# A change to a kernel

A Trainium2 kernel in Tile for eight cores. Each change is traced through the code before it is run; then its result is given, and at the end why.

## The inputs

From the reference program:

~~~python
D_MODEL = 2048
BATCH = 1
SEQ = 256
DEPTH = 1
ATTN_HEADS = 16
ATTN_HEAD_DIM = 128
ATTN_W = ATTN_HEADS * ATTN_HEAD_DIM
SSM_HEADS = 32
SSM_HEAD_DIM = 64
SSM_W = SSM_HEADS * SSM_HEAD_DIM
MIX_W = ATTN_W + SSM_W
SSM_GROUPS = 8
SSM_HEADS_PER_GROUP = SSM_HEADS // SSM_GROUPS
SSM_STATE = 128
CONV_WIDTH = 5
CONV_DIM = SSM_W + 2 * SSM_GROUPS * SSM_STATE
CHUNK = 128
IN_W = 3 * ATTN_W + SSM_W + CONV_DIM + 2 * SSM_HEADS
DILATED_PATTERNS = ((128, 1), (512, 4), (2048, 16))
BLK = 64
NUM_BUCKETS = 32
MAX_DISTANCE = 1024
NEG_INF = -1e30
D_FF = 4 * D_MODEL
EPS = 1e-6
kernel_name = "hybrid_dilated_attn_ssd_block"
_drawn_inputs = setup_float32
def setup_float32(seed: int = 0) -> dict:
    key = jax.random.key(0)
    ks = jax.random.split(key, 20)
    f32 = jnp.float32
    nrm = lambda k, shape, s: jax.random.normal(k, shape, f32) * s
    dt0 = jnp.exp(jax.random.uniform(ks[8], (DEPTH, 2, SSM_HEADS), f32,
                                     math.log(1e-3), math.log(1e-1)))
    return {
        "x": nrm(ks[0], (BATCH, SEQ, D_MODEL), 1.0),
        "norm_mix_g": 1.0 + nrm(ks[1], (DEPTH, D_MODEL), 0.02),
        "w_in": nrm(ks[2], (DEPTH, D_MODEL, IN_W), D_MODEL ** -0.5),
        "q_norm_g": 1.0 + nrm(ks[3], (DEPTH, ATTN_HEAD_DIM), 0.02),
        "k_norm_g": 1.0 + nrm(ks[4], (DEPTH, ATTN_HEAD_DIM), 0.02),
        "rel_bias": nrm(ks[5], (NUM_BUCKETS, ATTN_HEADS), 0.5),
        "conv_w": nrm(ks[6], (DEPTH, CONV_WIDTH, CONV_DIM), CONV_WIDTH ** -0.5),
        "conv_b": nrm(ks[7], (DEPTH, CONV_DIM), 0.01),
        "dt_bias": dt0 + jnp.log(-jnp.expm1(-dt0)),
        "a_log": jnp.log(jax.random.uniform(ks[9], (DEPTH, 2, SSM_HEADS), f32, 1.0, 16.0)),
        "d_skip": 1.0 + nrm(ks[10], (DEPTH, SSM_HEADS), 0.1),
        "ssd_norm_g": 1.0 + nrm(ks[11], (DEPTH, SSM_W), 0.02),
        "w_out": nrm(ks[12], (DEPTH, MIX_W, D_MODEL), MIX_W ** -0.5),
        "norm_mlp_g": 1.0 + nrm(ks[13], (DEPTH, D_MODEL), 0.02),
        "w_up": nrm(ks[14], (DEPTH, D_MODEL, D_FF), D_MODEL ** -0.5),
        "w_down": nrm(ks[15], (DEPTH, D_FF, D_MODEL), D_FF ** -0.5),
    }
def setup_float32(seed=0):
    import zlib
    import numpy as np
    out = dict(_drawn_inputs(seed))
    spreads = {}
    factors = {'norm_mix_g': 2.921,
     'q_norm_g': 8.0,
     'k_norm_g': 8.0,
     'conv_b': 5.512,
     'ssd_norm_g': 4.533,
     'norm_mlp_g': 3.404}
    for name, (base, spread) in spreads.items():
        noise = np.random.default_rng([zlib.crc32(name.encode()), seed]).standard_normal(out[name].shape)
        drawn = base * np.exp(spread * noise) if base else spread * noise
        out[name] = __import__('jax').numpy.asarray(drawn.astype(out[name].dtype))
    for name, factor in factors.items():
        out[name] = (out[name] * factor).astype(out[name].dtype)
    return out
def setup_inputs():
    return {k: jnp.asarray(v).astype(jnp.bfloat16) for k, v in setup_float32(0).items()}
~~~

## The kernel

This version passes the check below.

~~~python
import math
import numpy as np
import ml_dtypes
import concourse.bass as bass
import concourse.tile as tile
from concourse.masks import make_identity
from concourse import mybir
BF = mybir.dt.bfloat16
F32 = mybir.dt.float32
AL = mybir.AluOpType
AF = mybir.ActivationFunctionType
AX = mybir.AxisListType
FR = mybir.dt.float32r
F16 = mybir.dt.float16
EPS = 1e-6
GROUPS = [list(range(8))]
def input_shard_spec():
    c = ("core_a", "core_b", "hbm")
    return {
        "rel_bias": (None, c),
        "dt_bias": (None, None, c),
        "a_log": (None, None, c),
        "d_skip": (None, c),
        "ssd_norm_g": (None, c),
        "norm_mlp_g": (None, c),
        "w_out": (None, None, c),
        "w_up": (None, None, c),
        "w_down": (None, None, c),
    }
def _consts():
    d = np.arange(512) - 255
    nb, max_exact = 16, 8
    n = np.abs(d)
    nf = np.maximum(n, 1).astype(np.float32)
    large = max_exact + (np.log(nf / np.float32(max_exact)) / np.float32(math.log(1024 / max_exact))
                         * np.float32(nb - max_exact)).astype(np.int32)
    large = np.minimum(large, nb - 1)
    bucket = (d > 0) * nb + np.where(n < max_exact, n, large)
    onehot = (np.arange(32)[:, None] == bucket[None, :]).astype(np.float32)
    mult = (n <= 64).astype(np.int64) + (d % 4 == 0) + (d % 16 == 0)
    logc = np.where(mult > 0, np.log(np.maximum(mult, 1)), -1e30).astype(np.float32)
    hi = logc.astype(ml_dtypes.bfloat16).astype(np.float32)
    lo_ = np.where(mult > 0, logc - hi, 0.0)
    onehot = np.concatenate([onehot, hi[None], lo_[None]]).astype(ml_dtypes.bfloat16)
    return onehot
def kernel(tc, ins, outs):
    nc = tc.nc
    onehot_np = _consts()
    onehot_d = nc.inline_tensor(onehot_np, name="conehot")
    x, w_in = ins["x"], ins["w_in"]
    out = outs[0]
    with (
        tc.sbuf_pool(name="sb", bufs=1) as sb,
        tc.psum_pool(name="ps", bufs=8) as pp,
        tc.tile_pool(name="dr", bufs=1, space=bass.MemoryType.DRAM) as dr,
        tc.manual_schedule(engines={mybir.EngineType.PE}),
    ):
        def ps(name, dt=F32):
            return pp.tile([128, 512] if dt == F32 else [128, 1024], dt, name=name, tag="ps")
        def rsqrt(o, i, bias=0.0):
            nc.scalar.activation(o, i, AF.Ln, bias=bias)
            return nc.scalar.activation(o, o, AF.Exp, scale=-0.5)
        def dep(cls, inst, deps):
            for d in deps:
                tc.add_manual_dep(inst.ins, d.ins.name,
                                  mybir.DependencyInfo(cls, mybir.DependencyReason.DATA), reason="order")
            return inst
        def after(inst, *deps):
            return dep(mybir.DependencyClass.Sync, inst, deps)
        def behind(inst, *deps):
            return dep(mybir.DependencyClass.NoSync, inst, deps)
        nc.scalar.preload_act_table_set("natural_log_exp_and_others")
        eps = sb.tile([128, 1], F32, name="eps")
        nc.vector.memset(eps[:], EPS)
        warm = sb.tile([128, 128], BF, name="warm", tag="ysq")
        nc.vector.memset(warm[:], 0.0)
        xt = sb.tile([128, 2, 2048], BF, name="xt", tag="xt")
        def xload(q, g):
            q.dma_start(out=xt[:, :, g * 512:(g + 1) * 512],
                        in_=x[0, :, g * 512:(g + 1) * 512].rearrange("(t p) c -> p t c", p=128))
        xload(nc.sync, 0)
        grow = sb.tile([16, 128], BF, name="grow")
        nc.scalar.dma_start(out=grow[:], in_=ins["norm_mix_g"][0, :].rearrange("(r c) -> r c", c=128))
        xload(nc.scalar, 1)
        identt = sb.tile([128, 128], BF, name="identt")
        make_identity(nc, identt[:])
        ident = identt[:]
        revt = sb.tile([128, 128], BF, name="revt")
        rev = revt[:]
        relb = sb.tile([34, 2], BF, name="relb")
        nc.vector.memset(relb[32:34, :], 1.0)
        nc.scalar.dma_start(out=relb[0:32, :], in_=ins["rel_bias"][:, :])
        onehot = sb.tile([34, 512], BF, name="onehot", tag="oh")
        nc.scalar.dma_start(out=onehot[:], in_=onehot_d[:, :])
        pid = nc.sync.partition_id()
        pidg = nc.gpsimd.partition_id()
        wqk = sb.tile([128, 2, 16, 256], BF, name="wqk", tag="wqk")
        wq, wk = wqk[:, 0], wqk[:, 1]
        wct = sb.tile([128, 16, 512], BF, name="wc", tag="wc")
        wc = wct[:]
        wB = sb.tile([128, 2, 16, 256], BF, name="wB", tag="wB")
        wv, wz = wB[:, 0], wB[:, 1]
        wdt = sb.tile([128, 16, 64], BF, name="wdt")
        def wload(dst, start, n, i, kk=8):
            nc.sync.dma_start(
                out=dst[:, i * kk:(i + 1) * kk, :],
                in_=w_in[0, i * kk * 128:(i + 1) * kk * 128, bass.ds(start, n)].rearrange("(k p) c -> p k c", p=128))
        Q0, K0 = pid * 256, pid * 256 + 2048
        wload(wq, Q0, 256, 0, 4)
        wload(wk, K0, 256, 0, 4)
        wload(wq, Q0, 256, 1, 4)
        xload(nc.sync, 2)
        wload(wk, K0, 256, 1, 4)
        xload(nc.sync, 3)
        wload(wq, Q0, 256, 2, 4)
        wload(wq, Q0, 256, 3, 4)
        wload(wk, K0, 256, 1)
        for i in range(2):
            wload(wc[:, :, 0:256], pid * 256 + 8192, 256, i)
        nc.sync.dma_start(out=wdt[:, :, 0:36],
                          in_=w_in[0, :, bass.ds(pid * 4 + 12288, 36)].rearrange("(k p) c -> p k c", p=128))
        for i in range(2):
            wload(wc[:, :, 256:384], pid * 128 + 10240, 128, i)
        for i in range(2):
            wload(wc[:, :, 384:512], pid * 128 + 11264, 128, i)
        crow = sb.tile([24, 128], BF, name="crow")
        for c in range(4):
            off = [0, 128, 2048, 3072][c]
            step = 256 if c < 2 else 128
            nc.gpsimd.dma_start(out=crow[c * 5:5 + c * 5, :],
                                in_=ins["conv_w"][0, :, bass.ds(pidg * step + off, 128)])
        cb_w = ins["conv_b"]
        nc.gpsimd.dma_start(out=crow[20:22, :], in_=cb_w[0, bass.ds(pidg * 256, 256)].rearrange("(r c) -> r c", c=128))
        nc.gpsimd.dma_start(out=crow[22:23, :], in_=cb_w[0:1, bass.ds(pidg * 128 + 2048, 128)])
        nc.gpsimd.dma_start(out=crow[23:24, :], in_=cb_w[0:1, bass.ds(pidg * 128 + 3072, 128)])
        dtb = sb.tile([128, 8], BF, name="dtb")
        nc.gpsimd.dma_start(out=dtb[:], in_=ins["dt_bias"][0:1].rearrange("o d h -> o (d h)").to_broadcast([128, 8]))
        alog = sb.tile([128, 8], BF, name="alog")
        nc.gpsimd.dma_start(out=alog[:], in_=ins["a_log"][0:1].rearrange("o d h -> o (d h)").to_broadcast([128, 8]))
        prow = sb.tile([6, 128], BF, name="prow")
        nc.gpsimd.dma_start(out=prow[4:5, :], in_=ins["q_norm_g"][:, :])
        nc.gpsimd.dma_start(out=prow[5:6, :], in_=ins["k_norm_g"][:, :])
        cst = sb.tile([128, 384], BF, name="cst")
        U, ones, L_ = [cst[:, i * 128:(i + 1) * 128] for i in range(3)]
        nc.gpsimd.memset(cst[:], 1.0)
        nc.gpsimd.memset(rev, 0.0)
        for o, cm, base, op, fill, st in ((U, -1, 0, AL.is_ge, 0.0, 1), (L_, 1, 0, AL.is_ge, 0.0, -1), (rev, 1, -127, AL.not_equal, 1.0, 1)):
            nc.gpsimd.affine_select(out=o, in_=o, compare_op=op, fill=fill, base=base, pattern=[[st, 128]], channel_multiplier=cm)
        o256 = sb.tile([128, 128], BF, name="o256")
        nc.vector.memset(o256[:], 1.0 / 256.0)
        onesr = sb.tile([128, 128], FR, name="onesr")
        nc.gpsimd.tensor_scalar(onesr[:], o256[:], 256.0, None, AL.mult)
        xp = sb.tile([128, 4, 260], BF, name="xp")
        nc.vector.memset(xp[:, :, 0:2], 0.0)
        nc.vector.memset(xp[:, :, 258:260], 0.0)
        wm_ps = ps("wm_ps")
        for i in range(6):
            nc.tensor.matmul(wm_ps[:], lhsT=warm[:], rhs=warm[:, 0:1].to_broadcast([128, 512]), start=True, stop=True)
        gT = sb.tile([128, 16], F32, name="gT")
        def gtr():
            gT_ps = ps("gT_ps", BF)
            nc.tensor.transpose(gT_ps[:, 0:16], grow[:], ident[0:16, 0:16])
            nc.vector.tensor_copy(gT[:], gT_ps[:, 0:16])
        hT = sb.tile([128, 16, 256], BF, name="hT")
        ha = hv = None
        def xtr(kg):
            nonlocal ha, hv
            if kg == 0:
                gtr()
            tp = [ps(f"xT{kg}{e}", BF) for e in range(2)]
            for j in range(4):
                k = kg * 4 + j
                for t in range(2):
                    o = (j // 2) * 256 + t * 128
                    nc.tensor.transpose(tp[j % 2][:, o:o + 128], xt[:, t, k * 128:(k + 1) * 128], ident)
            for j in range(4):
                k = kg * 4 + j
                src = tp[j % 2][:, (j // 2) * 256:(j // 2) * 256 + 256]
                if j % 2 == 0:
                    hv = nc.vector.tensor_scalar(hT[:, k, :], src, gT[:, k:k + 1], None, AL.mult)
                else:
                    ha = nc.scalar.activation(hT[:, k, :], src, AF.Copy, scale=gT[:, k:k + 1])
        q_ps, k_ps = ps("q_ps"), ps("k_ps")
        def qkproj(o, w, k0, n=4):
            for k in range(k0, k0 + n):
                for t in range(2):
                    nc.tensor.matmul(o[:, t * 256:(t + 1) * 256], lhsT=hT[:, k, t * 128:(t + 1) * 128], rhs=w[:, k, :],
                                     start=(k == 0 and t == 0), stop=(k == 15 and t == 1))
        xtr(0)
        for i in range(2):
            nc.tensor.matmul(wm_ps[:, 0:256], lhsT=warm[:], rhs=warm[:, 0:1].to_broadcast([128, 256]), start=True, stop=True)
        qkproj(q_ps, wq, 0)
        xtr(1)
        qkproj(k_ps, wk, 0)
        qkproj(q_ps, wq, 4)
        xtr(2)
        qkproj(k_ps, wk, 4)
        xtr(3)
        rb_ps = ps("rb_ps")
        nc.tensor.matmul(rb_ps[0:2, :], lhsT=relb[:], rhs=onehot[:], start=True, stop=True)
        rbt = sb.tile([2, 2, 512], BF, name="rbt", tag="zt")
        cT_ps = ps("cT_ps", BF)
        nc.tensor.transpose(cT_ps[:, 0:24], crow[:], ident[0:24, 0:24])
        cT = sb.tile([128, 24], F32, name="cT")
        qkproj(q_ps, wq, 8, 8)
        revs = sb.tile([128, 64], BF, name="revs")
        for i in range(2):
            pr = slice(i * 64, i * 64 + 64)
            nc.gpsimd.tensor_copy(revs[pr, :], rev[pr, 64 - i * 64:128 - i * 64])
        identf = sb.tile([128, 128], F16, name="identf")
        nc.gpsimd.tensor_copy(identf[:], ident)
        nc.sync.dma_start(out=prow[0:2, :], in_=ins["norm_mlp_g"][0, :].rearrange("(r c) -> r c", c=128))
        nc.sync.dma_start(out=prow[2:4, :], in_=ins["ssd_norm_g"][0, :].rearrange("(r c) -> r c", c=128))
        dsk = sb.tile([128, 4], BF, name="dsk")
        nc.sync.dma_start(out=dsk[:], in_=ins["d_skip"][0:1, :].to_broadcast([128, 4]))
        for i in range(2):
            wload(wz, pid * 256 + 6144, 256, i)
        for i in range(2):
            wload(wv, pid * 256 + 4096, 256, i)
        wo = sb.tile([128, 32, 256], BF, name="wo")
        for i in (2, 3, 0, 1):
            nc.sync.dma_start(out=wo[:, i * 8:(i + 1) * 8, :],
                              in_=ins["w_out"][0, i * 1024:(i + 1) * 1024, :].rearrange("(k p) c -> p k c", p=128))
        wu0 = sb.tile([128, 8, 1024], BF, name="wu0")
        wuc = [wu0]
        wus = ins["w_up"][0].rearrange("(r c p) n -> c p r n", c=2, p=128)
        def load_up(c, i, n=2, o=0):
            return nc.sync.dma_start(out=wuc[c][:, i * 2 + o:i * 2 + o + n, :], in_=wus[c, :, i * 2 + o:i * 2 + o + n, :])
        uplate = [lambda: load_up(0, 3), lambda: load_up(1, 0, 1), lambda: load_up(1, 0, 1, 1)] + [lambda i=i: load_up(1, i) for i in range(1, 4)]
        junk = sb.tile([128, 2, 2048], BF, name="junk", tag="M")
        ssx = sb.tile([128, 2], F32, name="ssx")
        behind(nc.scalar.activation(junk[:, 0], xt[:, 0, :], AF.Square, accum_out=ssx[:, 0:1]), ha)
        behind(nc.vector.scalar_tensor_tensor(junk[:, 1], xt[:, 1, :], 1.0, xt[:, 1, :], AL.mult, AL.mult, accum_out=ssx[:, 1:2]), hv)
        ms1 = sb.tile([128, 2], F32, name="ms1")
        nc.vector.tensor_scalar(ms1[:], ssx[:], 1.0 / 2048.0, EPS, AL.mult, AL.add)
        s1 = sb.tile([128, 2], F32, name="s1")
        rsqrt(s1[:], ms1[:])
        em1 = sb.tile([128, 2], F32, name="em1")
        nc.vector.tensor_scalar(em1[:], ms1[:], EPS, None, AL.mult)
        dg = sb.tile([128, 2, 128], FR, name="dg")
        for t in range(2):
            dgl = nc.vector.tensor_scalar(dg[:, t, :], ident, s1[:, t:t + 1], None, AL.mult)
        nc.scalar.activation(rbt[:, 0, :], rb_ps[0:2, :], AF.Copy)
        behind(nc.vector.tensor_scalar(cT[:], cT_ps[:, 0:24], 0.5, None, AL.mult), dgl)
        nc.vector.tensor_tensor(rbt[:, 1, :], rb_ps[0:2, :], rbt[:, 0, :], AL.subtract)
        diagw = sb.tile([128, 6, 128], BF, name="diagw")
        for j in range(6):
            q = 15 + j if j < 5 else 23
            nc.gpsimd.tensor_scalar(diagw[:, j, :], ident, cT[:, q:q + 1], None, AL.mult)
        xown = sb.tile([128, 2, 256], BF, name="xown")
        nc.gpsimd.tensor_copy(xown[:], xt[:, :, bass.ds(pidg * 256, 256)])
        rbd = dr.tile([2, 2, 512], BF, name="rbd")
        nc.gpsimd.dma_start(out=rbd[:].rearrange("l h n -> h l n"), in_=rbt[:])
        R = sb.tile([128, 960], BF, name="R", tag="R")
        src = rbd[:]
        win = bass.AP(tensor=src.tensor, offset=src.offset, ap=[[1024, 2], [1, 64], [1, 960]])
        Abc = sb.tile([128, 8], F32, name="Abc")
        behind(nc.scalar.activation(Abc[:], alog[:], AF.Exp), ha)
        behind(nc.vector.tensor_scalar(Abc[:], Abc[:], -1.0, None, AL.mult), hv)
        qkproj(k_ps, wk, 8, 8)
        dt_ps = ps("dt_ps")
        s1bc_ps = ps("s1bc_ps")
        nc.tensor.matmul(s1bc_ps[:, 0:256], lhsT=onesr[:], rhs=dg[:].rearrange("p a b -> p (a b)"), start=True, stop=True)
        s1bc = sb.tile([128, 256], F32, name="s1bc")
        nc.vector.tensor_copy(s1bc[:], s1bc_ps[:, 0:256])
        qn = sb.tile([128, 2, 4, 128], F16, name="qn", tag="wu1")
        sq = sb.tile([128, 2, 4, 128], BF, name="sq", tag="t4")
        ssq = sb.tile([128, 2, 4], F32, name="ssq")
        rs = sb.tile([128, 2, 4], F32, name="rs")
        for t in range(2):
            for i in range(2):
                o = t * 256 + i * 128
                nc.scalar.activation(sq[:, t, i, :], q_ps[:, o:o + 128], AF.Square, accum_out=ssq[:, t, i:i + 1])
                nc.scalar.activation(sq[:, t, 2 + i, :], k_ps[:, o:o + 128], AF.Square, accum_out=ssq[:, t, 2 + i:3 + i])
        nc.vector.scalar_tensor_tensor(rs[:], ssq[:], 1.0 / 128.0, em1[:].unsqueeze(2).to_broadcast([128, 2, 4]), AL.mult, AL.add)
        ri = rsqrt(rs[:].rearrange("p a b -> p (a b)"), rs[:].rearrange("p a b -> p (a b)"))
        pT = sb.tile([128, 6], F32, name="pT")
        MLPG, SSDG = 0, 2
        qg = sb.tile([128, 1], F32, name="qg")
        xc = sb.tile([128, 4, 256], BF, name="xc")
        def proj(pj, c, k0=0, k1=16):
            cc = 0
            for k in range(k0, k1):
                nc.tensor.matmul(pj[:, cc * 256:(cc + 1) * 256], lhsT=wc[:, k, c * 128:(c + 1) * 128], rhs=hT[:, k, :],
                                 start=(k == 0), stop=(k == 15))
        def xmul(pj, c):
            cc = 0
            return nc.vector.tensor_tensor(xp[:, c, 2:258], pj[:, cc * 256:(cc + 1) * 256], s1bc[:], AL.mult)
        acc = sb.tile([128, 4, 256], F32, name="acc", tag="t1")
        ee = sb.tile([128, 2, 256], F32, name="ee", tag="y")
        def tap0(c):
            nc.scalar.activation(acc[:, c, :], xp[:, c, 0:256], AF.Identity, scale=cT[:, c * 5:c * 5 + 1], bias=cT[:, 20 + c:21 + c])
        def tap(c, *js):
            for j in js:
                nc.vector.scalar_tensor_tensor(acc[:, c, :], xp[:, c, j:j + 256], cT[:, c * 5 + j:c * 5 + j + 1], acc[:, c, :], AL.mult, AL.add)
        def silu1(c, src=None):
            e = ee[:, c % 2, :]
            i = acc[:, c, :] if src is None else src
            ti = nc.scalar.activation(e, i, AF.Tanh)
            return ti, nc.vector.scalar_tensor_tensor(xc[:, c, :], e, 1.0, i, AL.add, AL.mult)
        def conv_pe(c):
            cv = ps("cv_ps")
            o = cv[:, 0:256]
            nc.tensor.matmul(o, lhsT=diagw[:, 5, :], rhs=ones[:, 0:1].to_broadcast([128, 256]), start=True, stop=False)
            for j in range(5):
                nc.tensor.matmul(o, lhsT=diagw[:, j, :], rhs=xp[:, c, j:j + 256], start=False, stop=(j == 4))
            return o
        def dtproj():
            for t in range(2):
                for k in range(16):
                    nc.tensor.matmul(dt_ps[:, t * 8:t * 8 + 8], lhsT=hT[:, k, t * 128:(t + 1) * 128], rhs=wdt[:, k, :].rearrange("p (d c) -> p d c", d=2)[:, :, 0:4], start=(k == 0), stop=(k == 15))
        xbc = [ps(f"xbc{c}") for c in range(2)]
        proj(xbc[0], 0, 0, 8)
        dtproj()
        proj(xbc[0], 0, 8, 16)
        proj(xbc[1], 1)
        dtt = sb.tile([128, 2, 8], F32, name="dtt")
        for t in range(2):
            nc.vector.scalar_tensor_tensor(dtt[:, t, :], dt_ps[:, t * 8:t * 8 + 8], s1[:, t:t + 1], dtb[:], AL.mult, AL.add)
        dta = sb.tile([128, 2, 8], F32, name="dta")
        dtd = nc.vector.scalar_tensor_tensor(dta[:], dtt[:], -1.0, dtt[:], AL.mult, AL.max)
        nc.scalar.activation(dta[:], dta[:], AF.Exp, scale=-1.0)
        dtl = nc.scalar.activation(dta[:], dta[:], AF.Ln, bias=1.0)
        dt = sb.tile([128, 2, 8], F32, name="dt")
        nc.vector.scalar_tensor_tensor(dt[:], dtt[:], 0.0, dta[:], AL.max, AL.add)
        av = sb.tile([128, 2, 8], F32, name="av")
        ahl = sb.tile([128, 2, 2, 8], BF, name="ahl")
        nc.vector.tensor_tensor(av[:], dt[:], Abc[:].unsqueeze(1).to_broadcast([128, 2, 8]), AL.mult)
        nc.vector.tensor_copy(ahl[:, 0, :, :], av[:])
        ah = nc.vector.tensor_tensor(ahl[:, 1, :, :], av[:], ahl[:, 0, :, :], AL.subtract)
        lnd = sb.tile([128, 2, 8], F32, name="lnd")
        nc.vector.tensor_scalar(lnd[:], dt[:], 1e-30, None, AL.max)
        li = nc.scalar.activation(lnd[:], lnd[:], AF.Ln)
        for t in range(2):
            behind(nc.vector.tensor_tensor(qn[:, t, 0:2, :], q_ps[:, t * 256:(t + 1) * 256].rearrange("p (a b) -> p a b", a=2),
                                    rs[:, t, 0:2].unsqueeze(2).to_broadcast([128, 2, 128]), AL.mult), dtd)
            for i in range(2):
                o = t * 256 + i * 128
                behind(nc.scalar.activation(qn[:, t, 2 + i, :], k_ps[:, o:o + 128], AF.Copy, scale=rs[:, t, 2 + i:3 + i]), dtl)
        behind(xmul(xbc[0], 0), ah)
        tap0(0)
        tap(0, 1)
        pre0 = behind(nc.scalar.preload_act_table_set("exp_and_others"), li, ri)
        W = sb.tile([128, 2, 4, 128], BF, name="W")
        Wt = sb.tile([128, 4, 128], BF, name="Wt")
        for s in range(2):
            def wmul(o, m, d):
                nc.gpsimd.tensor_tensor(o, m.unsqueeze(1).to_broadcast([128, 4, 128]),
                                        dt[:, s, d * 4:d * 4 + 4].unsqueeze(2).to_broadcast([128, 4, 128]), AL.mult)
            wmul(W[:, s], U, 0)
            wmul(Wt[:], L_, 1)
            wl = nc.gpsimd.tensor_tensor(W[:, s], W[:, s], Wt[:], AL.add)
        dskh = sb.tile([128, 2], F32, name="dskh")
        for hh in range(2):
            pr = slice(hh * 64, hh * 64 + 64)
            behind(nc.gpsimd.tensor_copy(dskh[pr, :], dsk[pr, :].rearrange("p (c h) -> p h c", h=2)[:, hh]), wl)
        dgd = sb.tile([128, 2, 128], BF, name="dgd")
        for c in range(2):
            dgi = nc.gpsimd.tensor_scalar(dgd[:, c, :], ident, dskh[:, c:c + 1], None, AL.mult)
        cs_ps = ps("cs_ps")
        def cum(o, lt, t, c0):
            for hl in range(2):
                nc.tensor.matmul(o, lhsT=lt, rhs=ahl[:, hl, t, c0:c0 + 4], start=(hl == 0), stop=(hl == 1))
        for t in range(2):
            cum(cs_ps[:, t * 8:t * 8 + 4], U, t, 0)
            cum(cs_ps[:, t * 8 + 4:t * 8 + 8], L_, t, 4)
        cum(cs_ps[:, 16:20], ones, 0, 0)
        cum(cs_ps[:, 20:24], ones, 1, 4)
        bd = sb.tile([128, 2, 8], F32, name="bd")
        nc.vector.tensor_tensor(bd[:].rearrange("p a b -> p (a b)"), lnd[:].rearrange("p a b -> p (a b)"), cs_ps[:, 0:16], AL.subtract)
        ncs = sb.tile([128, 2, 8], F32, name="ncs")
        nc.vector.tensor_scalar(ncs[:].rearrange("p a b -> p (a b)"), cs_ps[:, 0:16], -1.0, None, AL.mult)
        bo = sb.tile([128, 2, 4], F32, name="bo")
        nc.vector.tensor_tensor(bo[:, 0, :], cs_ps[:, 16:20], bd[:, 0, 0:4], AL.add)
        nc.vector.tensor_tensor(bo[:, 1, :], cs_ps[:, 20:24], bd[:, 1, 4:8], AL.add)
        E = sb.tile([128, 2, 4, 256], BF, name="E")
        D = sb.tile([128, 2, 4, 128], F32, name="D", tag="t4")
        behind(nc.gpsimd.dma_start(out=R[:], in_=win), wl)
        for i in range(3):
            after(load_up(0, i), dgi)
        dec = {}
        def decay(t, d):
            o = dec[t, d] = ps(f"dec{t}{d}")
            for h in range(4):
                for hl in range(2):
                    nc.tensor.matmul(o[:, h * 128:(h + 1) * 128], lhsT=ahl[:, hl, t, d * 4 + h:d * 4 + h + 1].to_broadcast([128, 128]),
                                     rhs=L_ if d else U, start=(hl == 0), stop=(hl == 1))
        def expo(s):
            lb = 1 - s
            for h in range(4):
                eo = nc.scalar.activation(E[:, s, h, lb * 128:(lb + 1) * 128], dec[lb, s][:, h * 128:(h + 1) * 128], AF.Exp, bias=bo[:, s, h:h + 1])
            return eo
        def expd_h(t, h):
            hb = slice(h * 128, h * 128 + 128)
            nc.scalar.activation(t1s[t][:, h, :], dec[t, 1][:, hb], AF.Identity, bias=ncs[:, t, 4 + h:5 + h])
            nc.vector.scalar_tensor_tensor(D[:, t, h, :], dec[t, 0][:, hb], ncs[:, t, h:h + 1], t1s[t][:, h, :], AL.add, AL.min)
        def expd(t):
            nc.scalar.activation(E[:, t, :, t * 128:(t + 1) * 128], D[:, t], AF.Exp)
            nc.gpsimd.tensor_tensor(E[:, t, :, t * 128:(t + 1) * 128], E[:, t, :, t * 128:(t + 1) * 128], W[:, t], AL.mult)
        t1s = [sb.tile([128, 4, 128], F32, name=f"t1{t}", tag=f"t1d{t}") for t in range(2)]
        for t, d in ((0, 0), (0, 1), (1, 0), (1, 1)):
            decay(t, d)
        xmul(xbc[1], 1)
        tap0(1)
        for h in range(4):
            expd_h(0, h)
            if h < 3:
                tap(0, 2 + h)
        expd(0)
        xbc += [ps(f"xbc{c}") for c in range(2, 4)]
        proj(xbc[2], 2)
        for h in range(4):
            expd_h(1, h)
            if h < 3:
                tap(1, 1 + h)
        expd(1)
        xmul(xbc[2], 2)
        tap(1, 4)
        tap0(2)
        silu1(0)
        expo(0)
        silu1(1)
        tap(2, 1)
        proj(xbc[3], 3)
        xmul(xbc[3], 3)
        eo = expo(1)
        tap(2, 2, 3, 4)
        tB = silu1(2)
        z_ps = ps("z_ps")
        def zproj(c, k0, k1):
            for k in range(k0, k1):
                nc.tensor.matmul(z_ps[:, c * 256:(c + 1) * 256], lhsT=wz[:, k, c * 128:(c + 1) * 128], rhs=hT[:, k, :],
                                 start=(k == 0), stop=(k == 15))
        zproj(0, 0, 16)
        tC = silu1(3, conv_pe(3))
        pT_ps = ps("pT_ps", BF)
        nc.tensor.transpose(pT_ps[:, 0:6], prow[:], ident[0:6, 0:6])
        behind(nc.vector.tensor_copy(pT[:], pT_ps[:, 0:6]), tB[1], tC[1])
        nc.vector.tensor_scalar(qg[:], pT[:, 4:5], 1.0 / math.sqrt(128.0), None, AL.mult)
        xs_ps = ps("xs_ps", BF)
        for s in range(2):
            for c in range(2):
                nc.tensor.transpose(xs_ps[:, s * 256 + c * 128:s * 256 + c * 128 + 128], xc[:, c, s * 128:(s + 1) * 128], ident)
        xs = sb.tile([128, 2, 256], BF, name="xs", tag="xs")
        behind(nc.scalar.activation(xs[:].rearrange("p a b -> p (a b)"), xs_ps[:, 0:512], AF.Copy), tB[0])
        zproj(1, 0, 8)
        late = sb.tile([128, 16, 256], BF, name="late", tag="wc")
        M = late[:, 0:8, :].rearrange("p (s h) l -> p s h l", s=2)
        cb_ps = ps("cb_ps")
        cbs = sb.tile([128, 2, 256], BF, name="cbs")
        for s in range(2):
            nc.tensor.matmul(cb_ps[:, s * 256:(s + 1) * 256], lhsT=xc[:, 2, s * 128:(s + 1) * 128], rhs=xc[:, 3, :], start=True, stop=True)
        ci = nc.scalar.activation(cbs[:].rearrange("p a b -> p (a b)"), cb_ps[:], AF.Copy)
        zproj(1, 8, 16)
        for s in range(2):
            mi = nc.vector.tensor_tensor(M[:, s], E[:, s], cbs[:, s, :].unsqueeze(1).to_broadcast([128, 4, 256]), AL.mult)
        z = sb.tile([128, 2, 256], F32, name="z", tag="z")
        zf = z[:].rearrange("p a b -> p (a b)")
        zo = nc.vector.scalar_tensor_tensor(z[:], z_ps[:].rearrange("p (a b) -> p a b", a=2), 0.5,
                                       s1bc[:].unsqueeze(1).to_broadcast([128, 2, 256]), AL.mult, AL.mult)
        behind(zo, mi)
        qkT = sb.tile([128, 4, 256], FR, name="qkT", tag="t1")
        for g in range(2):
            qkT_ps = ps(f"qkT_ps{g}", F16)
            for i in range(2):
                for t in range(2):
                    nc.tensor.transpose(qkT_ps[:, i * 256 + t * 128:i * 256 + t * 128 + 128], qn[:, t, g * 2 + i, :], identf[:])
            o = qkT[:, g * 2:g * 2 + 2, :].rearrange("p a b -> p (a b)")
            if g == 0:
                qe = nc.scalar.activation(o, qkT_ps[:, 0:512], AF.Copy, scale=qg[:])
                ez = sb.tile([128, 512], F32, name="ez", tag="th")
                zi = nc.scalar.activation(ez[:], zf, AF.Tanh)
            else:
                qe = nc.scalar.activation(o, qkT_ps[:, 0:512], AF.Copy, scale=pT[:, 5:6])
        pre6 = behind(nc.scalar.preload_act_table_set("natural_log_exp_and_others"), zi, ci, qe)
        nc.vector.scalar_tensor_tensor(zf, ez[:], 1.0, zf, AL.add, AL.mult)
        wuc.append(sb.tile([128, 8, 1024], BF, name="wu1", tag="wu1"))
        v_pss = [ps("v_ps0")]
        vv = sb.tile([128, 2, 256], BF, name="vv")
        def vproj(t, k0=0, k1=16):
            for k in range(k0, k1):
                nc.tensor.matmul(v_pss[t][:, 0:256], lhsT=hT[:, k, t * 128:(t + 1) * 128], rhs=wv[:, k, :],
                                 start=(k == 0), stop=(k == 15))
        vproj(0, 0, 8)
        y_ps = ps("y_ps")
        for c in range(2):
            def yo(hh):
                return y_ps[hh * 64:hh * 64 + 64, c * 256:(c + 1) * 256]
            for s in range(2):
                for hh in range(2):
                    h = 2 * c + hh
                    nc.tensor.matmul(yo(hh), lhsT=xs[:, s, h * 64:(h + 1) * 64], rhs=M[:, s, h, :], start=(s == 0), stop=False)
            for hh in range(2):
                nc.tensor.matmul(yo(hh), lhsT=dgd[:, c, hh * 64:hh * 64 + 64], rhs=xc[:, c, :], start=False, stop=True)
        y = sb.tile([128, 2, 256], F32, name="y", tag="y")
        ysq = sb.tile([128, 2, 256], BF, name="ysq", tag="ysq")
        yqs = []
        for c in range(2):
            nc.vector.tensor_tensor(y[:, c, :], y_ps[:, c * 256:(c + 1) * 256], z[:, c, :], AL.mult)
            yqs.append(behind(nc.scalar.activation(ysq[:, c, :], y[:, c, :], AF.Square), pre6))
        yn_ps = ps("yn_ps")
        rst = sb.tile([128, 256], F32, name="rst")
        mixS = sb.tile([128, 512], BF, name="mixS")
        gA = sb.tile([128, 8, 512], BF, name="gA")
        gS = sb.tile([128, 8, 512], BF, name="gS")
        gX = [sb.tile([128, 8, 256], BF, name=f"gX{c}") for c in range(2)]
        gQ = sb.tile([128, 8, 2], F32, name="gQ")
        gH01 = sb.tile([128, 2, 8, 512], BF, name="gH01", tag="wqk")
        gH2 = sb.tile([128, 8, 512], BF, name="gH2", tag="xt")
        gH3 = sb.tile([128, 2, 8, 256], BF, name="gH3", tag="M")
        gH = [gH01[:, 0], gH01[:, 1], gH2[:]]
        half = [slice(0, 256), slice(256, 512)]
        gO = [gA[:, :, half[t]] for t in range(2)]
        shared = [gA[:], gS[:], gX[0][:], gX[1][:], gQ[:], gH01[:], gH2[:], gH3[:]]
        with tc.collective(replica_groups=GROUPS, shared_outs=shared, sems=16) as cc:
            used = iter(range(16))
            def gather(*pairs):
                i = next(used)
                inc = sum(cc.remote_dma_broadcast_einops(d, s_, remote_sem=cc.sems[i], repeat="R p f -> S p R f") for d, s_ in pairs)
                cc.wait_inc(cc.sems[i], inc, acquire=[d for d, _ in pairs])
            P = sb.tile([128, 2, 2, 256], BF, name="P", tag="P")
            nmx = sb.tile([128, 4], F32, name="nmx")
            den = sb.tile([128, 4], F32, name="den")
            rden = sb.tile([128, 4], F32, name="rden")
            vproj(0, 8, 16)
            def vcopy(t):
                return nc.scalar.activation(vv[:, t, :], v_pss[t][:, 0:256], AF.Copy, scale=s1[:, t:t + 1])
            v0 = behind(vcopy(0), *yqs)
            s_pss = [ps(f"s_ps{h}") for h in range(2)]
            for h in range(2):
                s_ps = s_pss[h]
                for qb in range(2):
                    o = s_ps[:, qb * 256:(qb + 1) * 256]
                    nc.tensor.matmul(o, lhsT=qkT[:, h, qb * 128:(qb + 1) * 128], rhs=qkT[:, 2 + h, :], start=(qb == 0), stop=False)
            v_pss.append(ps("v_ps1"))
            vproj(1, 0, 3)
            for c in range(2):
                nc.tensor.matmul(yn_ps[:, 0:256], lhsT=o256[:], rhs=ysq[:, c, :], start=(c == 0), stop=(c == 1))
            for h in range(2):
                s_ps = s_pss[h]
                for qb in range(2):
                    o = s_ps[:, qb * 256:(qb + 1) * 256]
                    ro = 128 - qb * 128
                    for b in range(2):
                        ob = ro + 64 - 64 * b
                        nc.tensor.matmul(o[64 * b:64 * b + 64], lhsT=revs[:], rhs=R[:, h * 512 + ob:h * 512 + ob + 256], start=False, stop=(qb == 1))
            ri2 = rsqrt(rst[:], yn_ps[:, 0:256], eps[:])
            def negmax(h, q0, q1):
                nc.vector.tensor_reduce(nmx[:, h * 2 + q0:h * 2 + q1], s_pss[h][:, q0 * 256:q1 * 256].rearrange("p (a b) -> p a b", b=256),
                                        AX.X, AL.max, negate=True)
            negmax(0, 0, 2)
            for c in range(2):
                nc.vector.scalar_tensor_tensor(mixS[:, half[c]], y[:, c, :], pT[:, SSDG + c:SSDG + 1 + c], rst[:], AL.mult, AL.mult)
                for q in ((half[1],) if c else (slice(0, 128), slice(128, 256))):
                    gather((gS[:, :, q], mixS[:, q]))
                if c == 0:
                    negmax(1, 0, 2)
            vproj(1, 3, 16)
            for h in range(2):
                s_ps = s_pss[h]
                for qb in range(2):
                    i = h * 2 + qb
                    pe = nc.scalar.activation(P[:, h, qb, :], s_ps[:, qb * 256:(qb + 1) * 256], AF.Exp, bias=nmx[:, i:i + 1], accum_out=den[:, i:i + 1])
                    behind(pe, ri2)
                nc.vector.reciprocal(rden[:, h * 2:h * 2 + 2], den[:, h * 2:h * 2 + 2])
                for qb in range(2):
                    i = h * 2 + qb
                    nc.vector.tensor_scalar(P[:, h, qb, :], P[:, h, qb, :], rden[:, i:i + 1], None, AL.mult)
            PT = sb.tile([128, 2, 2, 256], BF, name="PT")
            pt_pss = [ps(f"pt_ps{h}", BF) for h in range(2)]
            o_pss = [ps(f"o_ps{h}") for h in range(2)]
            x2_ps = [ps(f"x2_ps{c}") for c in range(2)]
            def xinit(c):
                for t in range(2):
                    nc.tensor.matmul(x2_ps[c][:, t * 128:(t + 1) * 128], lhsT=xown[:, t, c * 128:(c + 1) * 128], rhs=ident, start=(t == 0), stop=False)
            def transp(h):
                pt_ps = pt_pss[h]
                for kb in range(2):
                    for qb in range(2):
                        o = kb * 256 + qb * 128
                        nc.tensor.transpose(pt_ps[:, o:o + 128], P[:, h, qb, kb * 128:(kb + 1) * 128], ident)
                nc.vector.tensor_copy(PT[:, h].rearrange("p a b -> p (a b)"), pt_ps[:, 0:512])
            xinit(0)
            xinit(1)
            transp(0)
            vcopy(1)
            mixA = sb.tile([128, 512], BF, name="mixA")
            def pv(h):
                for kb in range(2):
                    nc.tensor.matmul(o_pss[h][:, 0:256], lhsT=vv[:, kb, h * 128:(h + 1) * 128], rhs=PT[:, h, kb, :],
                                     start=(kb == 0), stop=(kb == 1))
                ma = nc.scalar.activation(mixA[:, half[h]], o_pss[h][:, 0:256], AF.Copy)
                gather((gA[:, :, half[h]], mixA[:, half[h]]))
                return ma
            wd01 = sb.tile([128, 2, 2, 8, 256], BF, name="wd01", tag="wB")
            wd = [wd01[:, 0], wd01[:, 1]]
            wds = ins["w_down"][0].rearrange("(r i m p) n -> i m p r n", r=8, i=4, m=2)
            def load_down(i, m, r0=0, r1=8):
                return nc.sync.dma_start(out=wd[i][:, m, r0:r1], in_=wds[i, m, :, r0:r1])
            def outp(c, w0, g, hh, last=False, r0=0, r1=8):
                for r in range(r0, r1):
                    nc.tensor.matmul(x2_ps[c][:, 0:256], lhsT=wo[:, w0 + r * 2 + hh, c * 128:(c + 1) * 128], rhs=g[:, r, half[hh]],
                                     start=False, stop=(last and r == 7))
            def outs0(c, t):
                q = slice(t * 128, t * 128 + 128)
                for r in range(8):
                    nc.tensor.matmul(x2_ps[c][:, q], lhsT=wo[:, 16 + r * 2, c * 128:(c + 1) * 128], rhs=gS[:, r, q], start=False, stop=False)
            outs0(0, 0)
            transp(1)
            pv(0)
            outs0(1, 0)
            ma = pv(1)
            for w in uplate[:2]:
                after(w(), ma)
            outs0(0, 1)
            outs0(1, 1)
            x2T = sb.tile([128, 2, 256], BF, name="x2T")
            x2g = sb.tile([128, 2, 256], BF, name="x2g")
            x2s = sb.tile([128, 2, 256], BF, name="x2s")
            for c in range(2):
                outp(c, 16, gS, 1, r0=2 * c)
                outp(c, 0, gA, 0)
                if c == 0:
                    outp(1, 16, gS, 1, r1=2)
                outp(c, 0, gA, 1, last=True)
                o = x2_ps[c][:, 0:256]
                xg = nc.vector.tensor_scalar(x2g[:, c, :], o, pT[:, MLPG + c:MLPG + 1 + c], None, AL.mult)
                gather((gX[c][:], x2g[:, c, :]))
                if c == 0:
                    for w in uplate[2:5]:
                        after(w(), xg)
                nc.scalar.activation(x2s[:, c, :], o, AF.Square)
                nc.vector.tensor_copy(x2T[:, c, :], o)
            wd23 = sb.tile([128, 2, 2, 8, 256], BF, name="wd23", tag="wo")
            wd += [wd23[:, 0], wd23[:, 1]]
            after(uplate[5](), xg)
            for i, m in ((0, 0), (0, 1), (1, 0), (1, 1)):
                after(load_down(i, m), xg)
            act = late[:, 8:16, :]
            up_ps = [ps(f"up_ps{i}") for i in range(4)]
            def upmm(c, r, m):
                kt = r * 2 + c
                nc.tensor.matmul(up_ps[m // 2][:, (m % 2) * 256:(m % 2) * 256 + 256], lhsT=wuc[c][:, r, m * 128:(m + 1) * 128],
                                 rhs=gX[c][:, r, :], start=(kt == 0 and m % 2 == 0), stop=(kt == 15 and m % 2 == 1))
            for r in range(8):
                for m in range(8):
                    upmm(0, r, m)
                if r == 3:
                    sx_ps = ps("sx_ps")
                    for t in range(2):
                        for c in range(2):
                            nc.tensor.matmul(sx_ps[:, t:t + 1], lhsT=x2s[:, c, t * 128:(t + 1) * 128], rhs=ones[:, 0:1], start=(c == 0), stop=(c == 1))
                    sxo = sb.tile([128, 2], F32, name="sxo")
                    nc.vector.tensor_copy(sxo[:], sx_ps[:, 0:2])
                    xk_ps = ps("xk_ps", BF)
                    for t in range(2):
                        for c in range(2):
                            nc.tensor.transpose(xk_ps[:, t * 256 + c * 128:t * 256 + c * 128 + 128], x2T[:, c, t * 128:(t + 1) * 128], ident)
                    x2k = sb.tile([128, 2, 256], BF, name="x2k", tag="oh")
                    nc.scalar.activation(x2k[:].rearrange("p a b -> p (a b)"), xk_ps[:, 0:512], AF.Copy)
            for i in range(4):
                for r in range(8):
                    for mm in range(2):
                        upmm(1, r, i * 2 + mm)
                rl = sb.tile([128, 512], F32, name=f"rl{i}", tag="z" if i % 2 else "th")
                nc.scalar.activation(rl[:], up_ps[i][:], AF.Relu)
                av_ = act[:, i * 2:i * 2 + 2, :].rearrange("p a b -> p (a b)")
                if i < 3:
                    ai = nc.vector.scalar_tensor_tensor(av_, up_ps[i][:], 0.0, rl[:], AL.max, AL.mult)
                    gather((gH[i], av_), *(((gQ[:], sxo[:]),) if i == 1 else ()))
                else:
                    at = av_.rearrange("p (t m f) -> p t m f", t=2, m=2)
                    v4 = [v.rearrange("p (m t f) -> p t m f", m=2, t=2) for v in (up_ps[i][:], rl[:])]
                    for t in range(2):
                        nc.vector.scalar_tensor_tensor(at[:, t], v4[0][:, t], 0.0, v4[1][:, t], AL.max, AL.mult)
                        gather((gH3[:, t], av_[:, t * 256:(t + 1) * 256]))
                if i < 2:
                    after(load_down(2, i), ai)
                if i == 2:
                    for m in range(2):
                        after(load_down(3, m), ai)
            ssum = sb.tile([128, 2], F32, name="ssum")
            nc.vector.tensor_reduce(ssum[:], gQ[:].rearrange("p r t -> p t r"), AX.X, AL.add)
            s2 = sb.tile([128, 2], F32, name="s2")
            nc.vector.tensor_scalar(ssum[:], ssum[:], 1.0 / 2048.0, EPS, AL.mult, AL.add)
            nc.vector.reciprocal(s2[:], ssum[:])
            one, three = ((0, 256),), ((0, 128), (128, 192), (192, 256))
            dn = {(t, c0): ps(f"dn{t}{c0}") for t, c0 in ((0, 0), (1, 0), (1, 128), (1, 192))}
            def down(i, t, cols):
                for q in range(16):
                    m, r = divmod(q, 8)
                    hs = gH3[:, t, r, m * 128:m * 128 + 128] if i == 3 else gH[i][:, r, m * 256 + t * 128:m * 256 + t * 128 + 128]
                    for c0, c1 in cols:
                        nc.tensor.matmul(dn[t, c0][:, c0:c1], lhsT=hs, rhs=wd[i][:, m, r, c0:c1],
                                         start=(i == 0 and q == 0), stop=(i == 3 and q == 15))
            def final(t, c0, c1):
                fo = sb.tile([128, c1 - c0], BF, name=f"fo{t}{c0}")
                fi = nc.vector.scalar_tensor_tensor(fo[:], dn[t, c0][:, c0:c1], s2[:, t:t + 1], x2k[:, t, c0:c1], AL.mult, AL.add)
                gather((gO[t][:, :, c0:c1], fo[:]))
                return fi
            def store(t):
                return nc.sync.dma_start(out=out[0, t * 128:(t + 1) * 128, :].rearrange("p (r f) -> p r f", r=8), in_=gO[t])
            for i in range(3):
                down(i, 0, one)
                down(i, 1, three)
            down(3, 0, one)
            final(0, 0, 256)
            for c in three:
                down(3, 1, (c,))
                final(1, *c)
            store(0)
            store(1)
~~~

## The check

Each version is built for the chip and then run in the instruction-level simulator with its race detector on. The run must end, and the outputs must be finite and agree with the reference within bounds. A version can fail by a data race, a semaphore race, a deadlock, NaN or inf, wrong values, a read of memory that it has not written, or a refusal by the build. The simulator fills memory that was never written with NaN and refuses most reads of bytes that still belong to an earlier tile. Tile gives a tile its slot at its first write; tiles of one tag take their slots in the order in which the code first writes them, while other ready work may be reordered; a deadlock over slots is found when the kernel is built. The race detector takes semaphore waits and drains, with what follows from them, as order. Queue order serves between TensorE's matmuls and transposes, except in the row-tile case below; on another engine it does not order a compute instruction's write after an earlier compute instruction's read, whatever the distance. It also counts as data races, when nothing orders them, two engines on one PSUM bank and 32-partition quadrant, reads included; two matmuls from different row tiles of one tiling mode into one bank and quadrant; and two Pool instructions in which different Q7 cores both read or both write the same 16 partitions, the cores being counted from each operand's start partition. A wait on an engine's compute instruction covers its earlier compute instructions. Most reads of SBUF or PSUM bytes last written under another tensor's name are refused, padding included.

## Change 1, to the kernel above

~~~diff
--- before.py
+++ after.py
@@ -550,7 +550,7 @@
                                         AX.X, AL.max, negate=True)
             negmax(0, 0, 2)
             for c in range(2):
-                nc.vector.scalar_tensor_tensor(mixS[:, half[c]], y[:, c, :], pT[:, SSDG + c:SSDG + 1 + c], rst[:], AL.mult, AL.mult)
+                (nc.gpsimd if c else nc.vector).scalar_tensor_tensor(mixS[:, half[c]], y[:, c, :], pT[:, SSDG + c:SSDG + 1 + c], rst[:], AL.mult, AL.mult)
                 for q in ((half[1],) if c else (slice(0, 128), slice(128, 256))):
                     gather((gS[:, :, q], mixS[:, q]))
                 if c == 0:
~~~

### Trace

1. The diff has one hunk. In `for c in range(2):` inside the collective, the engine of `scalar_tensor_tensor` becomes `(nc.gpsimd if c else nc.vector)`. Trip c=0 stays on Vector; trip c=1 goes to Pool. It touches `mixS[:, 256:512]`, `y[:, 1, :]`, `pT[:, 3:4]` and `rst`. No tag, shape, index or PSUM bank is altered, and no allocation is added.

2. Operands at c=1.
   - Out is `mixS[:, half[1]]`, `[128, 256]` BF in SBUF.
   - In0 is `y[:, 1, :]`, `[128, 256]` F32 from `sb`.
   - The scalar is `pT[:, SSDG + 1:SSDG + 2]` = column 3, `[128, 1]` F32.
   - In1 is `rst[:]`, `[128, 256]` F32.
   
   Is any of them in PSUM, which the Trainium skill's page "PSUM — Partial Sum Buffer" forbids to GpSimd? `y` is `sb.tile(..., tag="y")`, `rst`, `pT` and `mixS` are `sb` tiles too. The PSUM sources `y_ps`, `yn_ps` and `pT_ps` were read earlier by Vector or Scalar. No operand is in PSUM.

3. Is the instruction itself available on Pool? The printed code runs `tensor_scalar`, `tensor_tensor`, `tensor_copy`, `memset` and `affine_select` on `nc.gpsimd`, but never `scalar_tensor_tensor`. Two-input elementwise work with `tensor_tensor` and a per-partition pointer scalar with `tensor_scalar(diagw..., cT[:, q:q + 1])` are both taken there. The combined form is not shown on this engine, and the Trainium skill does not say whether Pool accepts it. A build refusal is therefore not excluded, but no printed line establishes one.

4. Who writes the inputs first?
   - `y[:, 1, :]` is written by `nc.vector.tensor_tensor(y[:, c, :], ...)` at c=1.
   - `rst` is written by the two Scalar activations in `rsqrt(rst[:], yn_ps[:, 0:256], eps[:])`.
   - `pT` is written by `nc.vector.tensor_copy(pT[:], pT_ps[:, 0:6])`.
   
   All use the same names that Pool reads. Does the move lose an order formerly given by Vector's own queue? Tile records read-after-write accesses and emits semaphores for any engine pair, so the Pool instruction gets waits on Vector and Scalar. Column 3 of `pT` comes from `prow[3]`, loaded by `prow[2:4]`. All bytes are written.

5. The output side. At c=0 Vector writes columns 0 to 255 of `mixS`, and two gathers read 0:128 and 128:256. At c=1 Pool writes 256:512, and one gather reads `mixS[:, half[1]]`. Do Vector and Pool touch the same bytes? No: the byte ranges are 0 to 511 and 512 to 1023 per partition. `mixS` is a tile with its own name and is written only here, so no earlier reader remains. The source of the third gather is tracked against the Pool write.

6. Later reuse of the inputs. Are `y`, `rst` or `pT` overwritten while Pool may still read? Tag `y` holds `ee` and then `y`, with nothing after. `rst` is untagged and not rewritten. `pT` is only read afterwards, in the `x2g` lines. No write can meet the slower Pool read.

7. Pool neighbours. Earlier Pool work includes the `dgd` tensor_scalars, the R load and the `E` multiplies. All the compute in it starts at partition 0 except the `revs` and `dskh` pieces at 64, far earlier. The new operands start at partition 0 over 128 partitions, so core k takes 16k to 16k+15 in each. Cross-core sharing with those that start at partition 0 does not arise.

8. Can a cycle form through the gathers? Gather order is unchanged: sems 0 and 1 at c=0, sem 2 at c=1, and `used` still yields at most 16. If descriptors or waits sit on Pool's queue, the new compute may follow the c=0 gathers. Its producers are `rst`, `y` and `pT`, none of which needs a received `gS`. The c=0 receipts depend only on peers' c=0 writes, which Vector still produces. `negmax(1, 0, 2)` on Vector needs only `s_pss[1]`. No closed wait appears. The implementation of `wait_inc` is left out.

9. Values. `(y * pT) * rst` with F32 inputs and a BF output is the same arithmetic; the GPSIMD reference page describes ordinary elementwise work there as fp32. The shared SBUF port only blocks, costing time.

10. Weighing: the riskiest new access is Pool's read of `rst` after Scalar's `Exp`, closed by Tile's tracking of `rst`, and its write is closed by the gather that reads `mixS[:, q]`. The one open point is whether the build takes this instruction on Pool, which nothing printed denies. The forecast is a pass, with build refusal as the main alternative.

Verdict before the run: it passes the check (chance of passing: 56 in 100).

### Result

The version was refused by the build.

~~~text
ValueError: I-818: Engine Pool is invalid for TensorScalarPtr instruction. Must be DVE. A scalar_tensor_tensor runs only on the Vector engine (DVE), and the compiler refuses the program. Use nc.vector.scalar_tensor_tensor
~~~

## Trying a fix

The build refuses TensorScalarPtr on engine Pool and says that a scalar_tensor_tensor runs only on DVE. Change 1 picks `nc.gpsimd` when `c` is 1, so the `mixS[:, half[1]]` product becomes the one such instruction on Pool; every other printed scalar_tensor_tensor is on `nc.vector`. Step 3 left this open without deciding it. The repair has to keep the c=1 product on Pool in forms that the printed code already uses there: a `tensor_scalar` with a per-partition pointer, as for `diagw`, and a `tensor_tensor`, as for `W`. The first can multiply `y[:, 1, :]` by `pT[:, 3:4]` in place, because the last other reader of that slice is the earlier Square into `ysq`. The second multiplies by `rst` into `mixS`. Going back to Vector would undo the change.

~~~diff
--- before.py
+++ after.py
@@ -551,5 +551,9 @@
             negmax(0, 0, 2)
             for c in range(2):
-                (nc.gpsimd if c else nc.vector).scalar_tensor_tensor(mixS[:, half[c]], y[:, c, :], pT[:, SSDG + c:SSDG + 1 + c], rst[:], AL.mult, AL.mult)
+                if c:
+                    nc.gpsimd.tensor_scalar(y[:, c, :], y[:, c, :], pT[:, SSDG + c:SSDG + 1 + c], None, AL.mult)
+                    nc.gpsimd.tensor_tensor(mixS[:, half[c]], y[:, c, :], rst[:], AL.mult)
+                else:
+                    nc.vector.scalar_tensor_tensor(mixS[:, half[c]], y[:, c, :], pT[:, SSDG + c:SSDG + 1 + c], rst[:], AL.mult, AL.mult)
                 for q in ((half[1],) if c else (slice(0, 128), slice(128, 256))):
                     gather((gS[:, :, q], mixS[:, q]))
~~~

Both Pool forms already build in this kernel, and the intermediate stays F32, so the values hold. The new risk is the in-place write of `y[:, 1, :]` after Scalar's Square has read it; Tile orders that pair. Both instructions start at partition 0, so each core reads its own partitions. No space is added. What remains is an unseen interaction with the collective's sends on Pool, which seems small. Chance of passing: 88 in 100.

The patched version passed the check.

The pass confirms that Pool takes both forms and that the in-place product keeps the values within bounds; it says nothing of a chip, where the patched version was not run. The patch cures the fault for the check. It gives up the single instruction, and its first product must wait for Scalar's Square; a fresh F32 tile would avoid that. That sends run on Pool rested on left-out lines.

## Why change 1 failed

The deciding rule belongs to the builder: a `scalar_tensor_tensor` is accepted only on the Vector engine, whatever its operands, shapes and order. Before the change both trips of the loop issued it through `nc.vector`, so the rule was met. The patched version meets it again at c=0 and issues two simpler instructions on Pool at c=1, with the intermediate kept in F32.

On a chip. The build refuses this version, so no program exists and nothing reaches a chip.

The trace in hindsight. Step 3 met the cause and let it go: "no printed line establishes one". It took the fused form as open because Pool takes `tensor_tensor` and a pointer scalar in `tensor_scalar` separately. The code gave a hint: every `scalar_tensor_tensor` in the passing kernel is on `nc.vector`, among them those for `junk`, `rs`, `dtt`, `tap`, `act` and `final`, while Pool receives only simpler forms. That is not the rule itself, which is a check of the builder. Step 10 named build refusal as the main alternative yet ranked it below a pass.

Step 8's bound stands: there are 16 gathers (three `gS`, two `gA`, two `gX`, three `gH`, two `gH3`, four `gO`), exactly `range(16)`, with none to spare. What steps 4 and 5 say of Tile's tracking was never tested on the refused version. For the patched version the matter of step 6 changes, since Pool now overwrites `y[:, 1, :]` after the Square has read it, and that version passed.

To carry over. When a change moves an instruction to Pool, check that this exact instruction is accepted there, not only its operands' memory and its component operations; a `scalar_tensor_tensor` is accepted only on Vector.
